# A change to a kernel

A Trainium2 kernel in raw Bass. Each change is traced through the code before it is run; then its result is given, and at the end why.

## The inputs

From the reference program:

~~~python
D_MODEL = 1024
BATCH = 1
SEQ = 256
DEPTH = 2
HEAD_DIM = 64
ATTN_SCALE = HEAD_DIM ** -0.5
SWA_HEADS = D_MODEL // 128
SWA_KV_HEADS = SWA_HEADS // 4
SWA_GROUP = SWA_HEADS // SWA_KV_HEADS
SWA_WINDOW = 128
SWA_BLOCK = 128
SC_WIDTH = D_MODEL // 2
SC_KSIZE = 3
MOBA_HEADS = D_MODEL // 128
MOBA_BLOCK = 256
MOBA_TOPK = 3
MOBA_QCHUNK = 32
N_ALIBI_HEADS = SWA_HEADS + MOBA_HEADS
FFN_HIDDEN = -(-8 * D_MODEL // (3 * 256)) * 256
ALPHA = (2 * DEPTH) ** 0.25
BETA = (8 * DEPTH) ** -0.25
LN_EPS = 1e-5
A_Q = SWA_HEADS * HEAD_DIM
A_KV = SWA_KV_HEADS * HEAD_DIM
C_QKV = MOBA_HEADS * HEAD_DIM
PROJ_SIZES = (A_Q, A_KV, A_KV,
              SC_WIDTH, SC_WIDTH, SC_WIDTH,
              C_QKV, C_QKV, C_QKV,
              D_MODEL, D_MODEL, D_MODEL)
PROJ_SPLITS = tuple(int(s) for s in np.cumsum(PROJ_SIZES)[:-1])
PROJ_WIDTH = int(sum(PROJ_SIZES))
GRID_W = 64
CTX_LEN = 256
N_MIXERS = 2
N_A_LAYERS = (DEPTH + 1) // 2
N_B_LAYERS = DEPTH // 2
CHUNK = 64
def setup_inputs(seed=0):
    out = dict(first_inputs(seed))
    for name, value in second_inputs(seed + 1).items():
        if name != "x":
            out[name + "_2"] = value
    return out
def setup_inputs(seed=0):
    import zlib
    import numpy as np
    out = dict(_drawn_inputs(seed))
    spreads = {}
    factors = {'attn_sinks': 8.0,
     'norm_mix_g_2': 5.526,
     'norm_ffn_g_2': 5.124,
     'final_norm_g_2': 2.714,
     'mlstm_conv_b_2': 8.0,
     'mlstm_igate_b_2': 8.0,
     'mlstm_head_norm_g_2': 8.0,
     'ret_group_norm_g_2': 8.0}
    for name, (base, spread) in spreads.items():
        noise = np.random.default_rng([zlib.crc32(name.encode()), seed]).standard_normal(out[name].shape)
        drawn = base * np.exp(spread * noise) if base else spread * noise
        out[name] = jnp.asarray(drawn.astype(out[name].dtype))
    for name, factor in factors.items():
        out[name] = (out[name] * factor).astype(out[name].dtype)
    return out
~~~

## The kernel

This version passes the check below. Parts that the changes do not touch are left out, as marked.

~~~python
import concourse.bass as bass
from concourse import mybir
from contextlib import ExitStack
F32 = mybir.dt.float32
U32 = mybir.dt.uint32
ALU = mybir.AluOpType
ACT = mybir.ActivationFunctionType
X_AXIS = mybir.AxisListType.X
P = 128
D = 1024
KT = D // P
SEQ = 256
TT = SEQ // P
# ... lines 14 to 17 left out
HEADS = 8
# ... lines 19 to 21 left out
HALF = 512
HIDDEN = 2816
FFN_TILES = HIDDEN // P
RING = 6
PANEL = 4096
# ... lines 27 to 35 left out
class BankPlan:
    REL, EV, TICK, HOLD = "rel", "ev", "tick", "hold"
# ... lines 38 to 76 left out
    def full(self, stage, key, i=0):
        _, v, per, _, _ = self.units[stage, key]
        return i * per + v
    def free(self, stage, key, i=0):
        _, _, _, u, per = self.units[stage, key]
        return i * per + (u + 1)
    def emptied(self, stage, key, i=0):
# ... lines 84 to 92 left out
def view(ap, *dims):
    names = "abcd"[:len(dims)]
    return ap.rearrange(f"p ({' '.join(names)}) -> p {' '.join(names)}", **dict(zip(names[1:], dims[1:])))
def spread(ap, n):
    return ap.unsqueeze(2).to_broadcast([ap.shape[0], ap.shape[1], n])
BLOCK1_ONLY = False
# ... lines 99 to 107 stand in the diff
STREAMS = 2
CTX, LAT = 0, 1
DV = D // HEADS
# ... lines 111 to 128 left out
def out_steps(tiles):
    R, last, steps = BankPlan.REL, tiles[-1], []
# ... lines 131 to 143 left out
def plan_second(banks):
    R = BankPlan.REL
# ... lines 146 to 154 left out
        for key in BESIDE0.get(h, ()):
# ... lines 156 to 172 left out
        for key in BESIDE1.get(h, ()):
# ... lines 174 to 191 left out
def plan_moe(banks, layer):
    R, EV = BankPlan.REL, BankPlan.EV
# ... lines 194 to 201 left out
        elif kind in "guy":
# ... lines 203 to 212 left out
def second_block(nc, ctx, banks, I, K, out, S):
# ... lines 214 to 217 left out
    ring, arena, ht, x, c, lnp, const, st = (S[n] for n in ("ring", "arena", "ht", "x", "c", "lnp", "const", "st"))
    ident, swap_mat, iota, tok_col, quad = (S[n] for n in ("ident", "swap_mat", "iota", "tok_col", "quad"))
    later_key, earlier_key, par, par2 = (S[n] for n in ("later_key", "earlier_key", "par", "par2"))
    mods = [S["mods_0"], S["mods_now"]]
    psum, pe_done, panel_in = S["psum"], S["pe_done"], S["panel_in"]
# ... lines 223 to 256 left out
    gb = view(ht[:, 0:2048], STREAMS, D)
# ... lines 258 to 323 left out
    def sync(sp, load_panel):
# ... lines 325 to 331 left out
        def experts(layer):
# ... lines 333 to 339 left out
            for kind, e in rest[:3] + [("u", 1)] + rest[3:]:
# ... lines 341 to 353 left out
                for h in range(2):
                    first, _, _ = banks.release[n[0] - RING]
                    sp.wait_ge(pe_done, first)
                    slot = n[0] % RING
                    sp.dma_start(view(ring[:, slot, :], PANEL // D, D), rows[:, 4 * h:4 * h + 4, :]
                                 ).then_inc(panel_in[slot], 32)
# ... lines 360 to 375 left out
    def gpsimd(pool):
# ... lines 377 to 398 left out
        for s in (CTX, LAT):
            pool.dma_start(gb[:, s, :], mods_rows[0, 1 - s:2 - s, 0:D].to_broadcast([P, D])).then_inc(gb_in, 16)
# ... lines 401 to 408 left out
        pool.dma_start(gb[:, LAT, :], mods_rows[1, 0:1, 0:D].to_broadcast([P, D])).then_inc(gb_in, 16)
# ... lines 410 to 412 left out
    def tensor(pe):
        mm, panel, state, transposes = nc.tensor.matmul, S["panel"], S["state"], S["transposes"]
        open_bank, wait_emptied = S["open_bank"], S["wait_emptied"]
# ... lines 416 to 424 left out
        def factors(c, k, slot, made_left, made_right):
            row = view(slot[:, 4 * (c in (2, 4)) + k, :], 2, 2, P)[:, :, 1 if c in (4, 7) else 0, :]
            left = made_left[c][:, k] if c in made_left else row
            a = SEQ * (c == 3)
            right = made_right[c][:, k, :] if c in made_right else hT[:, 4 * (c in (2, 3)) + k, a:a + SEQ]
            return left, right
        def project(stage, keys, slot, lhs):
            for t, key in keys:
                bank = open_bank(pe, stage, key)
                for k in range(KT):
                    last = mm(bank, lhs[:, k, P * t:P * t + P], slot[:, k, :], start=k == 0, stop=k == KT - 1)
                last.then_inc(pe_done, 1)
# ... lines 437 to 445 left out
        for i in range(4):
            n, part = i // 2, i % 2
            if part == 0:
                slot = panel(0, HALF)
            for name, two in unit_banks(i):
                bank = open_bank(pe, "mix0", ("qk", i, name))
                for j, c in enumerate(two):
# ... lines 453 to 456 left out
                    for k in range(4):
                        left, right = factors(c, k, slot, qk_left, qk_right)
# ... lines 459 to 462 left out
        bank = open_bank(pe, "mix0", ("gr",))
# ... lines 464 to 467 left out
        bank = open_bank(pe, "mix0", ("rb",))
# ... lines 469 to 476 left out
        def key_value(i):
# ... lines 478 to 480 left out
            for name, two in unit_banks(i):
                bank = open_bank(pe, "mix1", ("kv", i, name))
                for j, c in enumerate(two):
# ... lines 484 to 488 left out
                    for k in range(4):
                        left, right = factors(c, k, state["kv"], kv_left, kv_right)
# ... lines 491 to 507 left out
        bank = open_bank(pe, "mix0", ("rbb",))
# ... lines 509 to 511 left out
        bank = open_bank(pe, "mix0", ("aT",))
# ... lines 513 to 603 left out
        def moe(layer):
# ... lines 605 to 636 left out
            def up(kind, e):
                bank = open_bank(pe, stage, (kind, e))
                for k in range(KT):
                    if k % 4 == 0:
# ... lines 641 to 645 left out
                        else:
                            slot = panel(0, D)
# ... lines 648 to 666 left out
            def down(e):
                pe.wait_ge(Q["hid_ready"], EXPERTS * layer + e + 1)
                bank = open_bank(pe, stage, ("y", e))
                for f in range(KT):
                    if f % 4 == 0:
                        slot = panel(0, D)
# ... lines 673 to 716 left out
        for n in range(2):
            slot = panel(0, HALF)
# ... lines 719 to 739 left out
        for h in range(HEADS + 1):
# ... lines 741 to 752 left out
            if h:
                pe.wait_ge(Q["w_ready"], HEADS + h)
# ... lines 755 to 770 left out
    def scalar(act):
        step, full_bank, wait_emptied = S["astep"], S["full_bank"], S["wait_emptied"]
        A = nc.scalar.activation
# ... lines 774 to 802 left out
        def take(stage, key, dst, func=ACT.Copy, part=None, scale=1.0, i=0):
            bank, freed = full_bank(act, stage, key, i)
            bank = bank if part is None else bank[:, 0:part]
            if len(dst.shape) == 3:
                bank = view(bank, dst.shape[1], dst.shape[2])
            A(dst, bank, func, scale=scale).then_inc(freed, 1)
# ... lines 809 to 829 left out
        for i in range(4):
            if i:
                wait_emptied(act, "mix0", ("qk", i - 1, "C"))
# ... lines 833 to 849 left out
        bank, freed = full_bank(act, "mix0", ("aT",))
# ... lines 851 to 854 left out
        for h in range(HEADS + 1):
            if h < HEADS:
# ... lines 857 to 875 left out
                A(st[:, 249:250], em[:, 0, 0:1], ACT.Copy).then_inc(Q["exp_w_ready"], 1)
# ... lines 877 to 901 left out
        def moe(layer):
# ... lines 903 to 908 left out
            A(logit_T[0:rows, :], bank[0:rows, 0:P], ACT.Copy).then_inc(freed, 1)
# ... lines 910 to 952 left out
        def first_product(i):
            if i:
                wait_emptied(act, "mix1", ("kv", i - 1, "C"))
            bank, _ = full_bank(act, "mix1", ("kv", i, "C"))
            A(kv_middle(i)[0], bank[:, 0:SEQ], ACT.Copy).then_inc(Q["kv_first_ready"], 1)
        act.wait_ge(Q["logg_abs_ready"], 1)
        step(A(logg_t, logg_t, ACT.Exp, scale=-1.0))
        A(logg_t, logg_t, ACT.Ln, bias=1.0).then_inc(Q["logg_sp_ready"], 1)
# ... lines 961 to 967 left out
        for h in range(HEADS + 1):
# ... lines 969 to 983 left out
            if h:
                bank, freed = full_bank(act, "mix1", ("o", h - 1))
                A(ry[:, :, DV * (h - 1):DV * h], view(bank[:, 0:SEQ], TT, DV), ACT.Copy).then_inc(freed, 1)
# ... lines 987 to 1003 left out
    def vector(dve):
        V = nc.vector
        step, full_bank, wait_emptied = S["vstep"], S["full_bank"], S["wait_emptied"]
        TS, STT, TTo = V.tensor_scalar, V.scalar_tensor_tensor, V.tensor_tensor
# ... lines 1008 to 1101 left out
        TTo(qk_right[5], b12, b11, ALU.subtract).then_inc(Q["h0_sums_ready"], 1)
        TTo(qk_left[5], a21, a22, ALU.add).then_inc(Q["qk_sums_ready"], 1)
        dve.wait_ge(Q["h0_sums_ready"], 1)
        TTo(qk_right[6], b22, qk_right[5], ALU.subtract).then_inc(Q["h0_sums_ready"], 1)
        dve.wait_ge(Q["qk_sums_ready"], 1)
        TTo(qk_left[6], qk_left[5], a11, ALU.subtract).then_inc(Q["qk_sums_ready"], 1)
        dve.wait_ge(Q["qk_sums_ready"], 2)
        TTo(qk_left[3], a12, qk_left[6], ALU.subtract).then_inc(Q["qk_sums_ready"], 1)
        TTo(qk_right[7], b22, b12, ALU.subtract).then_inc(Q["h0_sums_ready"], 1)
        TTo(a21, a11, a21, ALU.subtract).then_inc(Q["qk_sums_ready"], 1)
        dve.wait_ge(Q["h0_sums_ready"], 2)
        TTo(qk_right[4], qk_right[6], b21, ALU.subtract).then_inc(Q["h0_sums_ready"], 1)
# ... lines 1114 to 1132 left out
        def second_sums():
# ... lines 1134 to 1137 left out
            TTo(qk_left[6], qk_left[5], a11, ALU.subtract).then_inc(Q["qk_sums_ready"], 1)
            dve.wait_ge(Q["qk_sums_ready"], 6)
            TTo(qk_left[3], a12, qk_left[6], ALU.subtract).then_inc(Q["qk_sums_ready"], 1)
            TTo(a21, a11, a21, ALU.subtract).then_inc(Q["qk_sums_ready"], 1)
        def query_key_parts(i):
# ... lines 1143 to 1148 left out
            one, sum_16, sum_167 = qk_middle
            to = [[qk_pad[:, (2 * i + h) % 4, s, 2:2 + SEQ] for s in range(STREAMS)] for h in range(2)]
# ... lines 1151 to 1153 left out
            TTo(sum_16, sum_16, part[5], ALU.add).then_inc(freed["A"], 1)
            TTo(to[0][0], one, part[2], ALU.add).then_inc(freed["C"], 1)
            wait_emptied(dve, "mix0", ("qk", i, "A"))
            TTo(to[0][1], sum_16, part[3], ALU.add).then_inc(freed["B"], 1)
            TTo(to[1][0], sum_167, part[4], ALU.subtract).then_inc(freed["D"], 1)
# ... lines 1159 to 1183 left out
        bank, freed = full_bank(dve, "mix0", ("gr",))
        TS(gate_rows, bank, gate_bias, None, ALU.add).then_inc(freed, 1)
        wait_emptied(dve, "mix0", ("gr",))
        bank, freed = full_bank(dve, "mix0", ("rb",))
# ... lines 1188 to 1211 left out
        bank, freed = full_bank(dve, "mix0", ("rbb",))
# ... lines 1213 to 1291 left out
        dve.wait_ge(Q["head_ss_ready"], HEADS)
# ... lines 1293 to 1304 left out
        def moe(layer):
# ... lines 1306 to 1320 left out
            TTo(lv, lv, spread(mx, EXPERTS), ALU.subtract).then_inc(Q["shift_ready"], 1)
# ... lines 1322 to 1443 left out
        def key_value_sums(n):
# ... lines 1445 to 1453 left out
            TTo(s2, s1, a11, ALU.subtract).then_inc(Q["kv_sums_ready"], 1)
            dve.wait_ge(Q["kv_sums_ready"], 4 * n + 2)
            TTo(s4, a12, s2, ALU.subtract).then_inc(Q["kv_sums_ready"], 1)
            TTo(a21, a11, a21, ALU.subtract).then_inc(Q["kv_sums_ready"], 1)
        def key_value_parts(i):
# ... lines 1459 to 1464 left out
            one, sum_16, sum_167 = (as_tile(i, a) for a in kv_middle(i))
# ... lines 1466 to 1468 left out
            TTo(sum_16, sum_16, part[5], ALU.add).then_inc(freed["A"], 1)
            TTo(kv_tile(i, 0, 0), one, part[2], ALU.add).then_inc(freed["C"], 1)
            wait_emptied(dve, "mix1", ("kv", i, "A"))
            TTo(kv_tile(i, 0, 1), sum_16, part[3], ALU.add).then_inc(freed["B"], 1)
            TTo(kv_tile(i, 1, 0), sum_167, part[4], ALU.subtract).then_inc(freed["D"], 1)
# ... lines 1474 to 1479 left out
        for n, (out, in0, in1) in enumerate(((kv_right[5], b12, b11), (kv_right[6], b22, kv_right[5]),
                                             (kv_right[7], b22, b12), (kv_right[4], kv_right[6], b21))):
            TTo(out, in0, in1, ALU.subtract).then_inc(Q["hT_sums_ready"], 1)
# ... lines 1483 to 1504 left out
        STT(out=logg, in0=logg, scalar=0.0, in1=logg_t, op0=ALU.min, op1=ALU.subtract).then_inc(Q["logg_ready"], 1)
# ... lines 1506 to 1572 left out
        bank, freed = full_bank(dve, "mix1", ("yT", 3))
# ... lines 1574 to 1583 left out
def program(nc, I, K, out):
    banks = BankPlan()
    R, EV = BankPlan.REL, BankPlan.EV
# ... lines 1587 to 1590 left out
    def sevens(q, count=1):
        steps = []
        for n in range(q, q + count):
            for name, _ in product_banks(n):
                steps += [("sv", n, name)] + [BankPlan.TICK] * (name == "A")
            steps += [R]
        return steps
# ... lines 1598 to 1606 stand in the diff
    layer += [("wo", 0, 0), ("wo", 0, 1), R, ("wo", 1, 0), ("wo", 1, 1), R]
    layer += [("x1T", 0, 0), ("x1T", 0, 1), ("ada", 0), R, ("ada", 1), R, ("x1T", 1, 0), ("x1T", 1, 1), ("ada", 2), R]
    for p in range(PAIRS):
        layer += sevens(FIRST["ff"] + p)
        layer += {0: [("adaT", 0)], 1: [("adaT", 1)], 2: [("adaT", 2)], 6: [("adaG",), R], 8: [("adaGT",)]}.get(p, [])
    layer += [EV] * 4 + [("dn", c) for c in SEVEN] + [R]
    layer += [R, ("ada", 3), R, ("ada", 10), R, ("ada", 11), R, ("adaT", 3), ("adaT", 10), ("adaT", 11)]
# ... lines 1614 to 1620 stand in the diff
    w_in, w_out = I["w_in"], I["w_out"]
    ctx = ExitStack()
    with ctx:
# ... lines 1624 to 1628 left out
        arena = sb("arena", [P, 16384])
# ... lines 1630 to 1643 left out
        par = sb("par", [P, 128])
# ... lines 1645 to 1649 left out
        zc, za = view(bz, HEADS, 384), view(arena[:, 3072:6144], HEADS, 384)
        aq, ak = view(arena[:, 6144:7168], 4, SEQ), arena[:, 7168:7424]
# ... lines 1652 to 1657 stand in the diff
        pt = view(arena[:, 13824:15360], 4, 384)
        dist_a, dist_c = arena[:, 15360:15744], arena[:, 15744:16128]
        cT = view(arena[:, 16128:16384], KT, 32)
        one_pad = sb("one_pad", [P, 40])
        ada_acc, ada_g = view(spare[:, :], 2, 2, HALF), arena[:, 8448:8704]
        ada_bias, ada_b = arena[:, 8704:8960], arena[:, 8960:9216]
        hid = view(arena[:, 0:5632], FFN_TILES, SEQ)
        ff = view(arena[:, 5632:6656], 2, 2, SEQ)
# ... lines 1666 to 1679 left out
        def phase(q):
            return (q >= FIRST["ga"]) + (q >= FIRST["ff"])
        def left_sums(q):
            return {n: view(a, 4, 2, P) for n, a in zip((5, 6, 3), S_PLACES[phase(q)])}
        def right_sums(q):
            return {n: view(a, 4, P) for n, a in T_PLACES[q >= FIRST["ff"]].items()}
# ... lines 1686 to 1700 stand in the diff
        w_sums = [[view(spare[:, 0:1024], 2, HALF), view(spare[:, 1024:2048], 2, HALF), view(arena[:, 14208:15232], 2, HALF)],
                  [view(ht[:, 1024 * m:1024 * m + 1024], 2, HALF) for m in range(3)],
# ... lines 1703 to 1705 left out
        xT = view(ht[:, 0:2048], KT, SEQ)
# ... lines 1707 to 1717 left out
        pe_done = sem("pe_done")
# ... lines 1719 to 1740 left out
        S = dict(locals())
# ... lines 1742 to 1753 left out
        def open_bank(pe, stage, key, i=0):
            b = banks.bank(stage, key)
            pe.wait_ge(bank_free[b], banks.free(stage, key, i))
            return psum[:, b, :]
        def full_bank(eng, stage, key, i=0):
            eng.wait_ge(pe_done, banks.full(stage, key, i))
            b = banks.bank(stage, key)
            return psum[:, b, :], bank_free[b]
        def wait_emptied(eng, stage, key, i=0):
            eng.wait_ge(bank_free[banks.bank(stage, key)], banks.emptied(stage, key, i))
        S.update(open_bank=open_bank, full_bank=full_bank, wait_emptied=wait_emptied)
# ... lines 1765 to 1819 left out
        def _(sp):
            def load_panel(n, width, parts):
# ... lines 1822 to 1824 left out
                slot = view(ring[:, n % RING, :], PANEL // width, width)
                for where, src in parts:
                    where = where if isinstance(where, tuple) else (slice(0, P), where)
                    sp.dma_start(slot[where], src).then_inc(panel_in[n % RING], 32 // len(parts))
# ... lines 1829 to 1841 left out
        def _(pool):
            for dst, at, src in par_parts[4:]:
                pool.dma_start(dst[at:at + src.shape[0], :], src).then_inc(par_rest_loaded, 16)
            for l in range(DEPTH):
                if l:
                    pool.wait_ge(sinks_used, l)
                pool.dma_start(sinks, I["attn_sinks"][l:l + 1, :].to_broadcast([P, HEADS])).then_inc(sinks_loaded, 16)
# ... lines 1849 to 1852 left out
                pool.wait_ge(pe_done, banks.full("layer", ("sv", FIRST["ff"] - 1, "D"), l))
# ... lines 1854 to 1874 left out
                pool.wait_ge(pe_done, banks.full("layer", ("sv", SEVENS - 1, "D"), l))
# ... lines 1876 to 1879 left out
        def _(pe):
            mm = nc.tensor.matmul
            state = {"panel": banks.stage_panels["layer"][0]}
            def panel(i, width):
                n = state["panel"]
                state["panel"] += 1
                per = state.get("per", 0)
                pe.wait_ge(panel_in[n % RING], i * (32 * per // RING) + 32 * (n // RING + 1))
                return view(ring[:, n % RING, :], PANEL // width, width)
# ... lines 1889 to 1896 left out
            for l in range(DEPTH):
# ... lines 1898 to 1918 left out
                def ada_rows_of(i):
                    state["panel"] += 1
                    bank = open_bank(pe, "layer", ("adaG",), l) if i == 0 else psum[:, banks.bank("layer", ("adaG",)), :]
                    pe.wait_ge(ada_ready, l * 6 + (i + 1))
                    for q in range(4):
                        last = mm(bank[32 * q:32 * q + 32, 0:SEQ], one_pad[:, 7 - i:39 - i],
# ... lines 1925 to 1933 stand in the diff
                def seven_products(q):
                    slot = panel(l, HALF)
                    for name, two in product_banks(q):
                        bank = open_bank(pe, "layer", ("sv", q, name), l)
                        for j, c in enumerate(two):
                            if c in (5, 6, 3, 7):
                                pe.wait_ge(sums_ready, 4 * (l * SEVENS + q) + {5: 1, 6: 2, 3: 3, 7: 4}[c])
                            if q == 0 and c in (5, 6, 7, 4):
# ... lines 1942 to 1948 stand in the diff
                                    last = mm(bank[:, a:a + P], left, right, start=k == 0, stop=k == 3)
                            if c == 3:
                                last.then_inc(pe_done, 1)
                        last.then_inc(pe_done, 1)
                seven_products(FIRST["b"])
                pe.wait_ge(par_loaded, 4 * 16)
                pe.wait_ge(par_rest_loaded, 4 * 16)
                bank = open_bank(pe, "layer", ("par",), l)
                nc.tensor.transpose(bank[:, 0:128], par_rows, ident)
# ... lines 1958 to 1973 stand in the diff
                    last = mm(bank[:, 0:SEQ], slot[:, k, 0:P], xT[:, k, :], start=k == 0, stop=k == KT - 1)
                last.then_inc(pe_done, 1)
                bank = open_bank(pe, "layer", ("av",), l)
                for t in range(TT):
                    for k in range(KT):
                        last = mm(bank[:, P * t:P * t + P], xT[:, k, P * t:P * t + P], slot[:, k, P:2 * P],
                                  start=k == 0, stop=k == KT - 1)
                last.then_inc(pe_done, 1)
                def scores(kind, q_of, k_of):
                    for h in range(HEADS):
                        bank = open_bank(pe, "layer", (f"s{kind}", h), l)
                        q, k = q_of(h), k_of(h)
# ... lines 1986 to 1995 stand in the diff
                def project(keys, slot, lhs, k_tiles=KT):
                    for t, key in enumerate(keys):
                        bank = open_bank(pe, "layer", key, l)
# ... lines 1999 to 2005 stand in the diff
                scores("c", lambda h: cq[64 * (h % 2):64 * (h % 2) + 64, h // 2, :],
                       lambda h: ck[64 * (h % 2):64 * (h % 2) + 64, h // 2, :])
# ... lines 2008 to 2028 left out
                wait_emptied(pe, "layer", ("av",), l)
                attend_values("a", lambda r, g: r + 4 * g, za, av, lambda h: 64 * (h // 4))
                pe.wait_ge(yb_ready, l + 1)
                project_T(("mb",), panel(l, D), yb, tiles=4, k_tiles=4)
                ada_rows_of(2)
                seven_products(FIRST["ga"])
                seven_products(FIRST["ga"] + 1)
                wait_emptied(pe, "layer", ("pva", 3), l)
                project_T(("ma",), panel(l, D), ya, tiles=4, k_tiles=4)
# ... lines 2038 to 2045 stand in the diff
                ada_rows_of(4)
                pe.wait_ge(merged_ready, l + 1)
                for n in range(2):
                    project([("wo", n, 0), ("wo", n, 1)], panel(l, HALF), merged)
                pe.wait_ge(cT_ready, l + 1)
                def ada(p):
                    slot = panel(l, HALF)
# ... lines 2053 to 2067 left out
                for p in range(PAIRS):
# ... lines 2069 to 2073 left out
                    if p == 8:
                        wait_emptied(pe, "layer", ("adaG",), l)
# ... lines 2076 to 2089 left out
                for d in range(4):
# ... lines 2091 to 2093 left out
                    for c in SEVEN:
                        if d == 0:
                            down[c] = open_bank(pe, "layer", ("dn", c), l)
                        for i in (2 * d, 2 * d + 1):
                            left, right = factors(c, i, slots[d], w_sums[d % 3])
# ... lines 2099 to 2103 left out
                for c in SEVEN:
                    for i in range(8, PAIRS):
                        left, right = factors(c, i, slots[i // 2], w_sums[i // 2 % 3])
# ... lines 2107 to 2117 left out
        def _(act):
# ... lines 2119 to 2124 left out
            for l in range(DEPTH):
                def take(key, dst, func=ACT.Copy, part=None):
                    bank, freed = full_bank(act, "layer", key, l)
                    bank = bank if part is None else bank[:, 0:part]
                    if len(dst.shape) == 3:
                        bank = view(bank, dst.shape[1], dst.shape[2])
                    A(dst, bank, func).then_inc(freed, 1)
# ... lines 2132 to 2138 left out
                def first_product(q):
                    if q:
                        wait_emptied(act, "layer", ("sv", q - 1, "C"), l)
                    bank, _ = full_bank(act, "layer", ("sv", q, "C"), l)
                    A(middle(q)[0], view(bank[:, 0:SEQ], 2, P), ACT.Copy).then_inc(first_ready, 1)
                def sigmoid(q):
                    for name in "ABCD":
                        wait_emptied(act, "layer", ("sv", q, name), l)
                    A(tiles_of(q), tiles_of(q), ACT.Sigmoid).then_inc(gate_ready, 1)
# ... lines 2148 to 2156 left out
                for t in range(TT):
                    take_x("xT", t)
                first_product(0)
                act.wait_ge(c_cols_ready, l + 1)
                for n in range(2):
                    ins = A(cT[:, :, n], par2[:, 48 + 8 * n:56 + 8 * n], ACT.Silu)
# ... lines 2163 to 2195 stand in the diff
                def ada_out(p):
                    take(("ada", p), ada_rows[p], part=P)
# ... lines 2198 to 2200 left out
                ada_out(0)
                ada_out(1)
# ... lines 2203 to 2214 stand in the diff
                    take(("dn", n), part, part=HALF)
                root(1, 0)
# ... lines 2217 to 2223 left out
        def _(dve):
# ... lines 2225 to 2238 left out
            for l in range(DEPTH):
                def weight_sums(q):
                    n_panel = SEVEN_PANELS[q]
                    dve.wait_ge(panel_in[n_panel % RING], l * (32 * LAYER_PANELS // RING) + 32 * (n_panel // RING + 1))
                    if q == FIRST["ga"]:
                        dve.wait_ge(pe_done, banks.full("layer", ("pta", 7), l))
                    elif q not in (0, FIRST["ff"]):
                        dve.wait_ge(pe_done, banks.full("layer", ("sv", q - 1, "A"), l) + 1)
                    w = view(ring[:, n_panel % RING, :], KT, 2, 2, P)
                    a11, a21, a12, a22 = (w[:, 4 * c:4 * c + 4, :, r, :] for c in range(2) for r in range(2))
                    made = left_sums(q)
                    s1, s2, s4 = made[5], made[6], made[3]
                    at = 4 * (l * SEVENS + q)
                    TTo(s1, a21, a22, ALU.add).then_inc(sums_ready, 1)
                    dve.wait_ge(sums_ready, at + 1)
                    TTo(s2, s1, a11, ALU.subtract).then_inc(sums_ready, 1)
                    dve.wait_ge(sums_ready, at + 2)
                    TTo(s4, a12, s2, ALU.subtract).then_inc(sums_ready, 1)
                    TTo(a21, a11, a21, ALU.subtract).then_inc(sums_ready, 1)
                def parts(q):
                    dve.wait_ge(first_ready, l * SEVENS + q + 1)
                    part, freed = {}, {}
                    for name, two in product_banks(q):
                        bank, freed[name] = full_bank(dve, "layer", ("sv", q, name), l)
# ... lines 2263 to 2277 stand in the diff
                    for t in range(TT):
                        for m in range(2):
                            wait_emptied(dve, "layer", ("xT", t, m), l)
                    b11, b12, b21, b22 = quarters()
                    made = right_sums(0)
                    for n, (out, in0, in1) in enumerate(((made[5], b12, b11), (made[6], b22, made[5]), (made[7], b22, b12),
                                                         (made[4], made[6], b21))):
                        TTo(out, in0, in1, ALU.subtract).then_inc(x_sums_ready, 1)
                        dve.wait_ge(x_sums_ready, 8 * l + (n + 1))
                def ada_sums(i, k0, k1):
                    n_panel = ADA_PANELS[i]
                    dve.wait_ge(panel_in[n_panel % RING], l * (32 * LAYER_PANELS // RING) + 32 * (n_panel // RING + 1))
                    if i >= 2:
                        first, per, _ = banks.release[ADA_PANELS[i - 2]]
                        dve.wait_ge(pe_done, l * per + first)
                    slot = view(ring[:, n_panel % RING, :], KT, HALF)
                    for k in range(k0, k1):
                        for n in range(2):
                            at = 2 * KT * i + 2 * k + n
                            acc, weight = ada_acc[:, i % 2, n, :], cT[:, k, n:n + 1]
                            if k == 0:
                                ins = TS(acc, slot[:, k, :], weight, None, ALU.mult)
                            else:
                                dve.wait_ge(ada_step, l * (12 * KT) + (at - 1))
                                ins = STT(out=acc, in0=slot[:, k, :], scalar=weight, in1=acc, op0=ALU.mult, op1=ALU.add)
                            ins.then_inc(ada_step, 1)
                    if k1 == KT:
                        dve.wait_ge(ada_step, l * (12 * KT) + (2 * KT * (i + 1)))
                        V.memset(st[:, 254:255], 0.0).then_inc(ada_ready, 1)
# ... lines 2307 to 2315 left out
                bank, freed = full_bank(dve, "layer", ("par",), l)
                V.tensor_copy(par[:, :], bank[:, 0:128])
                V.tensor_copy(par2[:, :], bank[:, 128:216]).then_inc(freed, 1)
                wait_emptied(dve, "layer", ("par",), l)
                V.memset(st[:, 253:254], 0.0).then_inc(c_cols_ready, 1)
                step(V.tensor_copy(conv_w[:, :, :], view(par2[:, 64 + l * 12:76 + l * 12], 3, 4)))
# ... lines 2322 to 2330 stand in the diff
                bh, bb, bc = bpart[:, 0], bpart[:, 1], bpart[:, 2]
                step(TTo(bh, bh, bc, ALU.mult))
# ... lines 2333 to 2362 left out
                step(STT(out=nmax, in0=rmax, scalar=-SCALE, in1=nsink, op0=ALU.mult, op1=ALU.min))
                TTo(recip, nmax, nsink, ALU.subtract).then_inc(nmax_ready["a"], 1)
# ... lines 2365 to 2389 stand in the diff
                        dve.wait_ge(gate_ready, 6 * l + (FIRST[f"g{kind}"] - FIRST["gb"] + m // 2 + 1))
                        g, o = gate[:, 2 * m:2 * m + 2, :], merged[:, 2 * m:2 * m + 2, :]
                        TTo(o if first else g, g, view(bank, 2, SEQ), ALU.mult).then_inc(freed, 1)
                        wait_emptied(dve, "layer", (f"m{kind}", m), l)
                        if not first:
                            ins = TTo(o, o, g, ALU.add)
                            if kind == "c" and m == 3:
                                ins.then_inc(merged_ready, 1)
                            else:
# ... lines 2399 to 2414 stand in the diff
                    wait_emptied(dve, "layer", ("adaG",), l)
                    dve.wait_ge(ada_bias_loaded, l * 64 + 64)
                    for q in range(4):
                        r = slice(32 * q, 32 * q + 6)
                        TTo(ada_b[r, :], ada_g[r, :], ada_bias[r, :], ALU.add).then_inc(ada_b_ready, 1)
# ... lines 2420 to 2464 left out
                def x_sums_made():
# ... lines 2466 to 2470 left out
                    for n, (out, in0, in1) in enumerate(((made[7], b22, b12), (b12, b12, b11), (made[6], b22, b12),
                                                         (made[4], made[6], b21))):
                        TTo(out, in0, in1, ALU.subtract).then_inc(x_sums_ready, 1)
# ... lines 2474 to 2477 left out
                def turned(a, b):
# ... lines 2479 to 2484 left out
                    TTo(s4, a12, s2, ALU.subtract).then_inc(hid_sums_ready, 1)
                def down_sums(d):
# ... lines 2487 to 2497 left out
                    TTo(t4, b21, t2, ALU.subtract).then_inc(w_sums_ready, 1)
# ... lines 2499 to 2519 left out
                dve.wait_ge(pe_done, banks.full("layer", ("sv", SEVENS - 1, "D"), l))
# ... lines 2521 to 2635 left out
~~~

## The check

Each version is built for the chip and then run in the instruction-level simulator with its race detector on. The run must end, and the outputs must be finite and agree with the reference within bounds. A version can fail by a data race, a semaphore race, a deadlock, NaN or inf, wrong values, a read of memory that it has not written, or a refusal by the build. The simulator fills memory that was never written with NaN and refuses most reads of bytes that still belong to an earlier tile.

## Change 1, to the kernel above

~~~diff
--- before.py
+++ after.py
@@ -99,9 +99,9 @@
 OUT_STORES = 2
 PAIRS = FFN_TILES // 2
 SEVEN = (1, 6, 5, 2, 3, 7, 4)
-FIRST = {"b": 0, "cq": 3, "ck": 4, "gb": 5, "ga": 7, "gc": 9, "ff": 11}
+FIRST = {"b": 0, "aq": 3, "cq": 4, "ck": 5, "cv": 6, "gb": 7, "ga": 9, "gc": 11, "ff": 13}
 SEVENS = FIRST["ff"] + PAIRS
-RUNS = (0, 3, 5, 7, 9, 11)
+RUNS = (0, 4, 7, 9, 11, 13)
 def product_banks(q):
     banks = (("A", (5, 6)), ("B", (3, 7)), ("C", (1, 2)), ("D", (4,)))
     return [banks[i] for i in (2, 0, 1, 3)] if q in RUNS else banks
@@ -1598,9 +1598,9 @@
     def branch(kind):
         return [(f"m{kind}", m) for m in range(4)] + [R]
     layer = [(BankPlan.HOLD, BANKS - 1, ("adaG",))] + [("xT", t, m) for t in range(TT) for m in range(2)]
-    layer += sevens(FIRST["b"]) + [("par",)] + sevens(FIRST["b"] + 1, 2)
-    layer += [("aq", 0), ("aq", 1), R, ("ak",), ("av",), R, EV] + [("sa", h) for h in range(HEADS)]
-    layer += sevens(FIRST["cq"]) + sevens(FIRST["ck"]) + [EV] + [("cv", 0), ("cv", 1), R] + [("sc", h) for h in range(HEADS)]
+    layer += sevens(FIRST["b"]) + [("par",)] + sevens(FIRST["b"] + 1, 3)
+    layer += [("ak",), ("av",), R, EV] + [("sa", h) for h in range(HEADS)]
+    layer += sevens(FIRST["cq"]) + sevens(FIRST["ck"]) + [EV] + sevens(FIRST["cv"]) + [("sc", h) for h in range(HEADS)]
     layer += sevens(FIRST["gb"], 2) + attend("a") + branch("b") + [EV]
     layer += sevens(FIRST["ga"], 2) + branch("a") + [EV]
     layer += sevens(FIRST["gc"], 2) + attend("c") + branch("c") + [EV]
@@ -1614,7 +1614,7 @@
     banks.plan("layer", layer, DEPTH)
     LAYER_PANELS = banks.stage_panels["layer"][1]
     ADA_PANELS, DOWN_PANEL = (5, 8, 13, 17, 21, 34), 39
-    SEVEN_PANELS = (0, 1, 2, 6, 7, 10, 11, 14, 15, 18, 19, 27, 28, 29, 30, 31, 32, 33, 35, 36, 37, 38)
+    SEVEN_PANELS = (0, 1, 2, 3, 6, 7, 9, 10, 11, 14, 15, 18, 19, 27, 28, 29, 30, 31, 32, 33, 35, 36, 37, 38)
     assert LAYER_PANELS % RING == 0
     if not BLOCK1_ONLY:
         plan_second(banks)
@@ -1652,6 +1652,7 @@
         cq, ck = view(arena[:, 7424:8448], 4, SEQ), view(arena[:, 8448:9472], 4, SEQ)
         gate_bc = view(arena[:, 6144:8192], 8, SEQ)
         gate_a = view(ht[:, 2048:4096], 8, SEQ)
+        ak_swapped = arena[:, 13824:14080]
         av = view(arena[:, 9472:9728], TT, P)
         cv = view(arena[:, 9728:10752], TT, HALF)
         ya, yb, yc = (view(arena[:, 10752 + 1024 * n:11776 + 1024 * n], 4, SEQ) for n in range(3))
@@ -1686,15 +1687,20 @@
         def middle(q):
             return [view(a, 2, P) for a in M_PLACES[phase(q)]]
         def tiles_of(q):
-            if q < 3:
+            if q < FIRST["aq"]:
                 four = bpart[:, q]
-            elif q < 5:
-                four = (cq, ck)[q - 3]
+            elif q < FIRST["gb"]:
+                four = (aq, cq, ck)[q - FIRST["aq"]]
             elif q < FIRST["ff"]:
-                four = (gate_bc, gate_a, gate_bc)[(q - 5) // 2][:, 4 * ((q - 5) % 2):4 * ((q - 5) % 2) + 4, :]
+                n = q - FIRST["gb"]
+                four = (gate_bc, gate_a, gate_bc)[n // 2][:, 4 * (n % 2):4 * (n % 2) + 4, :]
             else:
                 return ff
             return four.rearrange("p (u h) s -> p u h s", u=2)
+        def quarter_of(q, r, t):
+            if q == FIRST["cv"]:
+                return view(cv[:, t, :], 2, 2, P)[:, :, r, :]
+            return tiles_of(q)[:, :, r, P * t:P * t + P]
         ada_rows = {p: arena[:, a:a + P] for p, a in
                     ((0, 6656), (1, 6784), (2, 9472), (3, 6912), (10, 6656), (11, 6784))}
         hid_sums = view(arena[:, 9984:14208], 3, PAIRS, P)
@@ -1925,9 +1931,11 @@
                                   ada_acc[:, i % 2, q // 2, SEQ * (q % 2):SEQ * (q % 2) + SEQ], start=i == 0, stop=i == 5)
                     last.then_inc(pe_done, 1)
                 def factor_pair(q, c, k, u, slot):
-                    w = slot[:, 4 * (c in (2, 4)) + k, SEQ * u:SEQ * u + SEQ]
+                    w = view(slot[:, 4 * (c in (2, 4)) + k, :], 2, 2, P)[:, :, 1 if c in (4, 7) else 0, :]
                     left_made, right_made = left_sums(q), right_sums(q)
-                    left = left_made[c][:, k, u, :] if c in left_made else w[:, P:SEQ] if c in (4, 7) else w[:, 0:P]
+                    left = left_made[c][:, k] if c in left_made else w
+                    if q != FIRST["cv"]:
+                        left = left[:, u, :]
                     if c in right_made:
                         return left, right_made[c][:, k, :]
                     return left, xT[:, 4 * (c in (2, 3)) + k, P * (c in (3, 5)):P * (c in (3, 5)) + P]
@@ -1942,7 +1950,10 @@
                                 pe.wait_ge(x_sums_ready, 8 * l + {5: 1, 6: 2, 7: 3, 4: 4}[c])
                             if q == FIRST["ff"] and c in (7, 5, 6, 4):
                                 pe.wait_ge(x_sums_ready, 8 * l + {7: 5, 5: 6, 6: 7, 4: 8}[c])
-                            for u in range(2):
+                            for k in range(4 if q == FIRST["cv"] else 0):
+                                left, right = factor_pair(q, c, k, 0, slot)
+                                last = mm(view(bank[:, SEQ * j:SEQ * j + SEQ], 2, P), right, left, start=k == 0, stop=k == 3)
+                            for u in range(0 if q == FIRST["cv"] else 2):
                                 for k in range(4):
                                     left, right = factor_pair(q, c, k, u, slot)
                                     a = SEQ * j + P * u
@@ -1958,16 +1969,7 @@
                 nc.tensor.transpose(bank[:, 128:216], par2_rows[0:88, :], ident[0:88, 0:88]).then_inc(pe_done, 1)
                 seven_products(FIRST["b"] + 1)
                 seven_products(FIRST["b"] + 2)
-                slot = panel(l, HALF)
-                for m in range(2):
-                    bank = open_bank(pe, "layer", ("aq", m), l)
-                    for h in range(2):
-                        for k in range(KT):
-                            for g in range(2):
-                                w = 64 * (4 * g + 2 * m + h)
-                                last = mm(bank[64 * g:64 * g + 64, SEQ * h:SEQ * h + SEQ], slot[:, k, w:w + 64],
-                                          xT[:, k, :], start=k == 0, stop=k == KT - 1)
-                    last.then_inc(pe_done, 1)
+                seven_products(FIRST["aq"])
                 slot = panel(l, SEQ)
                 bank = open_bank(pe, "layer", ("ak",), l)
                 for k in range(KT):
@@ -1986,10 +1988,11 @@
                         mm(bank[:, 0:P], q[:, 0:P], k[:, 0:P], start=True, stop=True)
                         mm(bank[:, P:3 * P], q[:, P:2 * P], k[:, 0:SEQ], start=True, stop=True).then_inc(pe_done, 1)
                 ada_rows_of(0)
-                for key in (("aq", 0), ("aq", 1), ("ak",)):
-                    wait_emptied(pe, "layer", key, l)
-                scores("a", lambda h: aq[64 * (h // 4):64 * (h // 4) + 64, h % 4, :],
-                       lambda h: ak[64 * (h // 4):64 * (h // 4) + 64, :])
+                for name in "ABCD":
+                    wait_emptied(pe, "layer", ("sv", FIRST["aq"], name), l)
+                wait_emptied(pe, "layer", ("ak",), l)
+                scores("a", lambda h: aq[64 * (h % 2):64 * (h % 2) + 64, h // 2, :],
+                       lambda h: (ak if h // 4 == h % 2 else ak_swapped)[64 * (h % 2):64 * (h % 2) + 64, :])
                 seven_products(FIRST["cq"])
                 seven_products(FIRST["ck"])
                 ada_rows_of(1)
@@ -1999,7 +2002,7 @@
                         for k in range(k_tiles):
                             last = mm(bank, lhs[:, k, P * t:P * t + P], slot[:, k, :], start=k == 0, stop=k == k_tiles - 1)
                         last.then_inc(pe_done, 1)
-                project([("cv", 0), ("cv", 1)], panel(l, HALF), xT)
+                seven_products(FIRST["cv"])
                 for q in (FIRST["cq"], FIRST["ck"]):
                     for name in "ABCD":
                         wait_emptied(pe, "layer", ("sv", q, name), l)
@@ -2038,8 +2041,8 @@
                 ada_rows_of(3)
                 seven_products(FIRST["gc"])
                 seven_products(FIRST["gc"] + 1)
-                wait_emptied(pe, "layer", ("cv", 0), l)
-                wait_emptied(pe, "layer", ("cv", 1), l)
+                for name in "ABCD":
+                    wait_emptied(pe, "layer", ("sv", FIRST["cv"], name), l)
                 attend_values("c", lambda r, g: 2 * r + g, zc, cv, lambda h: 64 * h)
                 wait_emptied(pe, "layer", ("pvc", 3), l)
                 project_T(("mc",), panel(l, D), yc, tiles=4, k_tiles=4)
@@ -2163,33 +2166,34 @@
                 ins.then_inc(cT_ready, 1)
                 first_product(1)
                 first_product(2)
-                for m in range(2):
-                    take(("aq", m), aq[:, 2 * m:2 * m + 2, :])
-                take(("ak",), ak, part=SEQ)
+                first_product(FIRST["aq"])
+                bank, freed = full_bank(act, "layer", ("ak",), l)
+                A(ak, bank[:, 0:SEQ], ACT.Copy)
+                for g in range(2):
+                    last = A(ak_swapped[64 * g:64 * g + 64, :], bank[64 - 64 * g:128 - 64 * g, 0:SEQ], ACT.Copy)
+                last.then_inc(freed, 1)
                 take(("av",), av, part=SEQ)
-                first_product(3)
+                first_product(FIRST["cq"])
                 exps("a", za).then_inc(exp_ready["a"], 1)
                 act.wait_ge(exp_ready["a"], 2 * l + 1)
                 step(A(sink_e, recip, ACT.Exp))
                 A(sink_e[:, 0:1], sink_e[:, 0:1], ACT.Copy).then_inc(exp_ready["a"], 1)
-                first_product(4)
-                for t in range(TT):
-                    take(("cv", t), cv[:, t, :])
-                first_product(5)
+                first_product(FIRST["ck"])
+                first_product(FIRST["cv"])
+                first_product(FIRST["gb"])
                 exps("c", zc).then_inc(exp_ready["c"], 1)
-                sigmoid(5)
-                first_product(6)
+                sigmoid(FIRST["gb"])
+                first_product(FIRST["gb"] + 1)
                 values_out("a", ya)
-                sigmoid(6)
-                first_product(7)
-                sigmoid(7)
-                first_product(8)
-                sigmoid(8)
-                first_product(9)
-                sigmoid(9)
-                first_product(10)
+                sigmoid(FIRST["gb"] + 1)
+                for n in range(2):
+                    first_product(FIRST["ga"] + n)
+                    sigmoid(FIRST["ga"] + n)
+                first_product(FIRST["gc"])
+                sigmoid(FIRST["gc"])
+                first_product(FIRST["gc"] + 1)
                 values_out("c", yc)
-                sigmoid(10)
+                sigmoid(FIRST["gc"] + 1)
                 def root(n, t):
                     act.wait_ge(var_ready, 4 * l + 2 * n + t + 1)
                     A(rstd[:, t:t + 1], rstd[:, t:t + 1], ACT.Sqrt).then_inc(std_ready, 1)
@@ -2203,12 +2207,12 @@
                 take_x("x1T", 1)
                 ada_out(2)
                 for p in range(PAIRS):
+                    if p == 7:
+                        take(("adaG",), ada_g, part=SEQ)
                     first_product(FIRST["ff"] + p)
                     for name in "ABCD":
                         wait_emptied(act, "layer", ("sv", FIRST["ff"] + p, name), l)
                     A(ff[:, 0], ff[:, 0], ACT.Silu).then_inc(sil_ready, 1)
-                    if p == 7:
-                        take(("adaG",), ada_g, part=SEQ)
                 act.wait_ge(ctx_ms_ready, l + 1)
                 A(st[:, 4:6], st[:, 4:6], ACT.Sqrt).then_inc(ctx_rms_ready, 1)
                 for n, part in ((1, part_1), (5, part_5)):
@@ -2263,15 +2267,14 @@
                         for j, m in enumerate(two):
                             part[m] = view(bank[:, SEQ * j:SEQ * j + SEQ], 2, P)
                     one, sum_16, sum_167 = middle(q)
-                    to = tiles_of(q)
                     step(TTo(sum_16, one, part[6], ALU.add))
                     step(TTo(sum_167, sum_16, part[7], ALU.add))
-                    TTo(to[:, :, 1, P:SEQ], sum_167, part[5], ALU.add)
+                    TTo(quarter_of(q, 1, 1), sum_167, part[5], ALU.add)
                     TTo(sum_16, sum_16, part[5], ALU.add).then_inc(freed["A"], 1)
-                    TTo(to[:, :, 0, 0:P], one, part[2], ALU.add).then_inc(freed["C"], 1)
+                    TTo(quarter_of(q, 0, 0), one, part[2], ALU.add).then_inc(freed["C"], 1)
                     wait_emptied(dve, "layer", ("sv", q, "A"), l)
-                    TTo(to[:, :, 0, P:SEQ], sum_16, part[3], ALU.add).then_inc(freed["B"], 1)
-                    TTo(to[:, :, 1, 0:P], sum_167, part[4], ALU.subtract).then_inc(freed["D"], 1)
+                    TTo(quarter_of(q, 0, 1), sum_16, part[3], ALU.add).then_inc(freed["B"], 1)
+                    TTo(quarter_of(q, 1, 0), sum_167, part[4], ALU.subtract).then_inc(freed["D"], 1)
                 def quarters():
                     return [xT[:, 4 * r:4 * r + 4, P * c:P * c + P] for r in range(2) for c in range(2)]
                 def input_sums():
@@ -2322,9 +2325,12 @@
                 weight_sums(2)
                 parts(1)
                 dve.wait_ge(cT_ready, l + 1)
-                ada_sums(0, 0, KT)
+                ada_sums(0, 0, 4)
+                weight_sums(FIRST["aq"])
                 parts(2)
-                weight_sums(3)
+                ada_sums(0, 4, KT)
+                weight_sums(FIRST["cq"])
+                parts(FIRST["aq"])
                 for q in range(3):
                     for name in "ABCD":
                         wait_emptied(dve, "layer", ("sv", q, name), l)
@@ -2365,25 +2371,27 @@
                 dve.wait_ge(nmax_ready["a"], l + 1)
                 V.memset(st[:, 252:253], 0.0).then_inc(sinks_used, 1)
                 ada_sums(1, 0, 4)
-                weight_sums(4)
-                parts(3)
+                weight_sums(FIRST["ck"])
+                parts(FIRST["cq"])
                 ada_sums(1, 4, KT)
+                weight_sums(FIRST["cv"])
+                parts(FIRST["ck"])
                 dve.wait_ge(exp_ready["a"], 2 * l + 2)
                 step(TTo(sums, sums, sink_e, ALU.add))
                 normalise("a", za)
-                parts(4)
-                weight_sums(5)
+                weight_sums(FIRST["gb"])
+                parts(FIRST["cv"])
                 dve.wait_ge(probs_ready["a"], l + 1)
                 logits("c", zc, dist_c, SLOPES[8:16])
                 TS(nmax, rmax, -SCALE, None, ALU.mult).then_inc(nmax_ready["c"], 1)
-                ada_sums(2, 0, 4)
-                weight_sums(6)
-                parts(5)
-                ada_sums(2, 4, KT)
-                parts(6)
+                ada_sums(2, 0, 3)
+                weight_sums(FIRST["gb"] + 1)
+                parts(FIRST["gb"])
+                ada_sums(2, 3, KT)
+                parts(FIRST["gb"] + 1)
                 dve.wait_ge(exp_ready["c"], l + 1)
                 normalise("c", zc)
-                weight_sums(7)
+                weight_sums(FIRST["ga"])
                 def merge(kind, gate, first=False):
                     for m in range(4):
                         bank, freed = full_bank(dve, "layer", (f"m{kind}", m), l)
@@ -2399,16 +2407,16 @@
                                 step(ins)
                 merge("b", gate_bc, first=True)
                 ada_sums(3, 0, 4)
-                weight_sums(8)
-                parts(7)
+                weight_sums(FIRST["ga"] + 1)
+                parts(FIRST["ga"])
                 ada_sums(3, 4, KT)
-                parts(8)
-                weight_sums(9)
+                parts(FIRST["ga"] + 1)
+                weight_sums(FIRST["gc"])
                 merge("a", gate_a)
-                weight_sums(10)
-                parts(9)
+                weight_sums(FIRST["gc"] + 1)
+                parts(FIRST["gc"])
                 ada_sums(4, 0, 4)
-                parts(10)
+                parts(FIRST["gc"] + 1)
                 ada_sums(4, 4, KT)
                 merge("c", gate_bc)
                 def ada_biased():
~~~

### Trace

1. The hunks in order.
 - FIRST, SEVENS, RUNS: adds "aq" = 3 and "cv" = 6; later numbers shift; SEVENS = 13 + 11 = 24.
 - Plan: `("aq", m)` and `("cv", t)` units become sevens groups.
 - SEVEN_PANELS: adds 3 and 9.
 - `ak_swapped` = arena[:, 13824:14080].
 - `tiles_of`, `quarter_of`: destinations for aq and cv.
 - `factor_pair`, `seven_products`: panel view; cv with the operands exchanged.
 - PE: aq and cv by `seven_products`; scores "a" picks `ak` or `ak_swapped`; waits on the new units.
 - ACT: first products renumbered, `ak` copied three times, `adaG` taken before product p == 7.
 - DVE: `parts` writes through `quarter_of`; `weight_sums`, `parts` and `ada_sums` reordered.

2. Panel numbers. PE consumes 0, 1, 2 (b), 3 (aq), 4 (ak/av), 5 (ada 0), 6 and 7 (cq, ck), 8 (ada 1), 9 (cv), 10 and 11 (gb). SEVEN_PANELS gives 3 at index 3, 9 at index 6 and 10 at index 7. Its length is 13 + 7 + 4 = 24 = SEVENS. The release plan has R per sevens group, R after av, and EV before "sa" and before cv, matching the calls of `ada_rows_of(0)` and `(1)`. Panel use stays one each for aq and cv, so LAYER_PANELS is unchanged.

3. pe_done ticks. Each group adds a TICK after A, and PE issues one extra increment at c == 3. The cv path leaves `last` set to its k = 3 matmul before `if c == 3`, so it ticks too. Both 3 and 6 are outside RUNS, so plan and PE both use A, B, C, D through the same `product_banks`. The counts agree.

4. sums_ready. PE waits for 4*(l*24+q)+1..4. DVE runs `weight_sums` as 2, aq 3, cq 4, ck 5, cv 6, gb 7, 8, ga 9, 10, gc 11, 12. For aq in layer 0 the values are 13..16; for cv 25..28; for gc+1 49..52. Order is unbroken on the printed lines; the ff calls are left out.

5. Does the DVE order deadlock? `weight_sums(aq)` precedes `parts(2)` and waits for product 3 of q = 2. With one bank held, seven remain; groups 1 and 2 need eight, so only D of group 2 needs a bank of group 1, which `parts(1)` has freed. A and B of group 2 proceed. `weight_sums(cq)` before `parts(aq)` has the same form, with `parts(2)` done. `weight_sums(cv)` follows `parts(cq)` and needs ck's A and product 3; PE has only `ada_rows_of(1)` between ck and cv, and `ada_sums(1, 4, KT)` comes earlier on DVE. `weight_sums(gb)` needs cv's A and product 3, with `parts(ck)` already done. No cycle here.

6. ACT against that. `first_product(aq)` waits for C of group 2, freed by `parts(2)`. Then come ak and av, which PE issues straight after aq. `first_product(cq)` needs `parts(aq)` and PE past scores "a"; DVE does `parts(aq)` before the logits that drain the "sa" banks. `first_product(ck)` follows exps "a", whose nmax DVE has already given. `first_product(cv)` and `(gb)` precede exps "c"; DVE reaches `parts(cv)` before logits "c", and gb's C product is issued after the scores. It progresses.

7. `ada_sums(0, 0, 4)` then `(0, 4, KT)`, and `(2, 0, 3)` then `(2, 3, KT)`: for i = 2, k = 3, n = 0, at = 32 + 6 = 38 and the wait is on 37; the first half ended with at = 37, whose increment makes 38 steps. The chain continues and ada_ready is issued once, at KT.

8. Gate counts. `merge` waits 6*l + (FIRST[g]-FIRST["gb"]+m//2+1): b 1..2, a 3..4, c 5..6. The sigmoid order is gb, gb+1, ga, ga+1, gc, gc+1. `tiles_of(7)` gives gate_bc[0:4], 9 gives gate_a[0:4], 12 gives gate_bc[4:8]. Correct.

9. Algebra of cv. A normal group forms W^T x, quarter (r, t) = feature half r, token half t. For cv, `mm(out, right, left)` puts tokens on partitions and columns (u, feature), the transpose of the same product. Left is [128, 2, 128] from `left_made[c][:, k]` or from the view of the panel; 256 moving columns, 1 KiB, inside one bank. `quarter_of` takes cv[:, t] as (u, r, 128), so column 256u + 128r, matching the panel's `(u, r, P)` split. The start flag of the second product clears only bits after the first product of the bank is complete, so no partial sum is lost.

10. Non-cv factor: the old `w[:, P:SEQ]` for c in (4, 7) is now index 1 of the r dimension, then `[:, u, :]`. Same bytes.

11. Head mapping. aq now holds head h in tile h//2 at partition 64*(h%2). Keys of group g sit at 64g in `ak`. `ak_swapped` at 64g holds group 1-g. h = 0: 0 == 0, ak at 0, group 0. h = 1: swapped at 64, group 0. h = 3: the same. h = 4: swapped at 0, group 1. h = 7: ak at 64, group 1. All agree, and both matmul operands start on the same partition.

12. The ACT copies into `ak_swapped` read PSUM at partition 64 and write SBUF at 0, and the reverse; both are quadrant starts, fp32. The increment sits on the last of three ACT instructions. The Trainium skill's TensorE page calls ACT a strict FIFO; this bank's wait covers the last copy, and the earlier copies are finished in order before it. The passing `par` evacuation relies on the same engine-order form. PE waits for ak to be emptied before scores.

13. Who else uses 13824:14080? `pt` (13824:15360) belongs to the attends, planned after gb, so after scores "a" on PE. `hid_sums` (9984:14208) is read by the down products of the previous layer; ACT writes `ak_swapped` only after a later pe_done of the same PE queue. The printed arena buffer of `w_sums` starts at 14208 and yc ends at 13824. S_PLACES, M_PLACES and T_PLACES are left out, so an overlap there cannot be settled.

14. aq (6144:7168) against gate_bc: `parts(gb)` follows logits "c", after all scores "a". `parts(gb+1)` writes 7168:8192 over ak and cq, also after every "sc" bank was read. cv is guarded by waits on ABCD of group cv before `attend_values("c")`.

15. Moving `take(("adaG",))` ahead of `first_product` at p == 7: PE issues the last ada rows (panel 34) before panel 35, which is product 7. The take needs nothing later than the following product does. It only frees the bank sooner.

16. Nothing printed fails. The riskiest access is `ak_swapped` in the region of `pt`, closed on the printed tenants by the PE order scores before attends and by `wait_emptied(pe, "layer", ("ak",), l)`. The remaining doubt is the left-out scratch places. The forecast is a pass.

Verdict before the run: it passes the check (chance of passing: 77 in 100).

### Result

The version passed the check. It also gave the right result on a Trainium2 chip.

## Why change 1 passed

A near version deadlocked:

~~~text
DeadlockException: Deadlock detected!
simulate(): machine quiescent with 11 timeline(s) still parked — deadlock:
  Core 0: ACT waits for PE, PE waits for ACT.
  Core 0: ACT is stuck at I-12700 (Activation, kernel.py:2146): pe_done (Sem106) is 180 and must be >= 183. PE I-2759 (Matmult, kernel.py:1960) would add 1, but comes 8 instructions after I-2751, where PE is stuck; 766 more instructions would add to it.
  Core 0: PE is stuck at I-2751 (EventSemaphore, just before kernel.py:1960): bank_free_7 (Sem114) is 1 and must be >= 2. ACT I-12707 (Activation, kernel.py:2134) would add 1, but comes 4 instructions after I-12700, where ACT is stuck; 57 more instructions would add to it.
[cut]
~~~

From that version to this one:

~~~diff
--- before.py
+++ after.py
@@ -2208,10 +2208,10 @@
                 ada_out(2)
                 for p in range(PAIRS):
+                    if p == 7:
+                        take(("adaG",), ada_g, part=SEQ)
                     first_product(FIRST["ff"] + p)
                     for name in "ABCD":
                         wait_emptied(act, "layer", ("sv", FIRST["ff"] + p, name), l)
                     A(ff[:, 0], ff[:, 0], ACT.Silu).then_inc(sil_ready, 1)
-                    if p == 7:
-                        take(("adaG",), ada_g, part=SEQ)
                 act.wait_ge(ctx_ms_ready, l + 1)
                 A(st[:, 4:6], st[:, 4:6], ACT.Sqrt).then_inc(ctx_rms_ready, 1)
~~~

The tightest place is the eviction of `("adaG",)`. The plan holds the last bank for it with `(BankPlan.HOLD, BANKS - 1, ("adaG",))`, and that hold ends after pair 6. The change makes aq and cv four units each instead of two, so the later units likely fall on other banks; the planner's lines are left out.

In the near version ACT ran `first_product(FIRST["ff"] + 7)` and the four waits before `take(("adaG",), ada_g, part=SEQ)`. Its message fits unit B of pair 7 on bank 7. ACT needs `pe_done` 183 for unit C while it is 180. A, the tick, B and C add one each, so 180 is the count after A. I-2759 is eight instructions after I-2751: likely the eight products of c == 3, the first in B. PE waits for `bank_free_7` to reach 2. The ACT increment at I-12707 would supply it. By the message it comes four instructions after I-12700, where ACT is stuck, and it fits the adaG take, the only call that the repair moves.

Now the take comes first at `p == 7`. It needs only the adaG products, which panel 34 places before panel 35, so ACT frees bank 7 and PE goes on. The rule comes from the code and the message: an in-order queue must not wait for a product that PE can issue only after it opens a bank which a later instruction of that same queue frees.

The trace in hindsight. The forecast was right. Step 15 decides it, and only partly: it shows that the take can safely come earlier, from panel 34 before panel 35, but misses that the old place deadlocks.

Step 15 is false in "It only frees the bank sooner". With the new plan the order breaks a cycle: the near version stopped with `pe_done` 180 of 183 and `bank_free_7` 1 of 2.

Step 16 names `ak_swapped` over `pt` as the riskiest access; the near version's run points to the adaG take. Step 5 counts seven rotating banks with the planner's lines left out, and step 13 leaves S_PLACES, M_PLACES and T_PLACES open. The pass settles both doubts in the simulator, and the right result on the chip supports it. Step 12 leans partly on the form of the passing `par` evacuation.

To carry over. When a change adds bank units ahead of a held bank's release, check which later group may get that bank, and that the engine evicting it does so before waiting for that group's products.
